# A change to a kernel

A Trainium2 kernel in Tile. Each change is traced through the code before it is run; then its result is given, and at the end why.

## The inputs

From the reference program:

~~~python
D_MODEL = 1024
BATCH = 1
SEQ = 2048
DEPTH = 1
DEC_BATCH = 1
DEC_SEQ = 4096
PAST_LEN = 128
D_MIX = D_MODEL
CHUNK = 128
A_HEADS = 4
A_WIDTH = 3 * D_MIX // 8
A_HEAD_DIM = A_WIDTH // A_HEADS
POOL_WINDOWS = (2, 4, 8, 16)
B_GROUPS = len(POOL_WINDOWS)
B_WIDTH = 3 * D_MIX // 8
B_GROUP_DIM = B_WIDTH // B_GROUPS
C_GROUPS = 4
C_WIDTH = D_MIX - A_WIDTH - B_WIDTH
C_GROUP_DIM = C_WIDTH // C_GROUPS
SPLIT_WIDTHS = (A_WIDTH, A_WIDTH, A_WIDTH, B_WIDTH, B_WIDTH, C_WIDTH, C_WIDTH)
IN_WIDTH = sum(SPLIT_WIDTHS)
EPS = 1e-6
kernel_name = "hybrid_sgu_pool_fourier_encoder"
_drawn_inputs = setup_inputs
def setup_inputs(seed: int = 0) -> dict:
    key = jax.random.key(seed)
    ks = jax.random.split(key, 14)
    f32 = jnp.float32
    nrm = lambda k, shape, s: (jax.random.normal(k, shape, f32) * s)
    return {
        "x_prompt": nrm(ks[0], (BATCH, SEQ, D_MODEL), 1.0),
        "x_sample": nrm(ks[1], (DEC_BATCH, DEC_SEQ, D_MODEL), 1.0),
        "pre_norm_g": 1.0 + nrm(ks[2], (DEPTH, D_MODEL), 0.05),
        "w_in": nrm(ks[3], (DEPTH, D_MODEL, IN_WIDTH), D_MODEL ** -0.5),
        "a_ln_g": 1.0 + nrm(ks[4], (DEPTH, A_WIDTH), 0.05),
        "a_ln_b": nrm(ks[5], (DEPTH, A_WIDTH), 0.02),
        "a_w_s": nrm(ks[6], (DEPTH, A_HEADS, CHUNK, CHUNK), CHUNK ** -0.5),
        "a_b_s": 1.0 + nrm(ks[7], (DEPTH, A_HEADS, CHUNK), 0.1),
        "b_w": nrm(ks[8], (DEPTH, B_GROUPS, B_GROUP_DIM, B_GROUP_DIM), B_GROUP_DIM ** -0.5),
        "b_scale": 1.0 + nrm(ks[9], (DEPTH, B_WIDTH), 0.1),
        "c_w": nrm(ks[10], (DEPTH, C_GROUPS, C_GROUP_DIM, C_GROUP_DIM), C_GROUP_DIM ** -0.5),
        "w_out": nrm(ks[11], (DEPTH, D_MIX, D_MODEL), D_MIX ** -0.5),
        "post_norm_g": 1.0 + nrm(ks[12], (DEPTH, D_MODEL), 0.05),
    }
def setup_inputs(seed=0):
    import zlib
    import numpy as np
    out = dict(_drawn_inputs(seed))
    spreads = {}
    factors = {'a_ln_g': 3.569, 'a_ln_b': 7.547}
    for name, (base, spread) in spreads.items():
        noise = np.random.default_rng([zlib.crc32(name.encode()), seed]).standard_normal(out[name].shape)
        drawn = base * np.exp(spread * noise) if base else spread * noise
        out[name] = __import__('jax').numpy.asarray(drawn.astype(out[name].dtype))
    for name, factor in factors.items():
        out[name] = (out[name] * factor).astype(out[name].dtype)
    return out
~~~

## The kernel

This version passes the check below. Parts that the changes do not touch are left out, as marked.

~~~python
import math
from contextlib import ExitStack
import numpy as np
import concourse.bass as bass
import concourse.tile as tile
from concourse import mybir
from concourse._compat import with_exitstack
F32 = mybir.dt.float32
F32R = mybir.dt.float32r
AF = mybir.ActivationFunctionType
ALU = mybir.AluOpType
P = 128
D = 1024
NK = D // P
TB = 512
NCH = TB // P
HB = TB // 2
SB = 2 * TB
SEQS = (4096, 2048)
# ... lines 20 to 24 left out
POOL_ORDER = np.concatenate([np.arange(256), np.arange(288, 384), np.arange(256, 288)])
# ... lines 26 to 59 left out
):
# ... lines 61 to 71 left out
    w0g, wpa, e0, rpool, e1 = pool("w0g", 2), pool("wpa", 12), pool("e0", 1), pool("rpool", 1), pool("e0b", 1)
# ... lines 73 to 75 left out
        return psum.tile(list(shape), F32, tag="ps", name=name)
# ... lines 77 to 107 left out
    def split(src, hi, lo, pool_lo=False):
        last_cast[0] = nc.scalar.copy(hi, src)
        return (nc.gpsimd if pool_lo else nc.vector).tensor_sub(lo, src, hi.bitcast(F32))
    def mm3(ps, lh, ll, rh, rl, first, last):
        nc.tensor.matmul(ps, lh, rh, start=first, stop=False, skip_group_check=True)
        nc.tensor.matmul(ps, lh, rl, start=False, stop=False, skip_group_check=True)
        last_product[0] = nc.tensor.matmul(ps, ll, rh, start=False, stop=last, skip_group_check=True)
    ORDER = ("P1", "P2", "X1", "X2", "Y1", "X3", "Y2")
# ... lines 116 to 122 stand in the diff
        eng.tensor_sub(b22, b22, b11)
        eng.tensor_sub(b21, b21, b22)
    def operands(quads, s1, make, order, sum_engines, prepare=None, store=None):
        a11, a12, a21, a22 = quads
        e = sum_engines
        src = {"P1": a11, "P2": a12, "X1": a11, "X2": a21, "Y1": s1, "X3": a22, "Y2": a12}
        for m in order:
            if m == "P1":
                if prepare:
                    prepare(0)
                op = make(a11, m)
# ... lines 134 to 139 left out
                if store:
                    store("Y1", s1)
                yield op
                continue
            elif m == "X1" and order[0] == "P1":
                e[1].tensor_sub(a11, s1, a11)
                if store:
                    store("X1", a11)
            elif m == "X2":
                e[2].tensor_sub(a21, a22, a11)
                if store:
                    store("X2", a21)
            elif m == "Y1":
                e[3].tensor_sub(a12, a12, a11)
                if store:
                    store("Y2", a12)
            yield make(src[m], m)
    last_split = [None]
    def make_operand(name, pool_lo=()):
        def make(src, m):
            hi = hpool.tile([P, 4, HB], F32R, tag="h", name=f"{name}_{m}h")
            lo = hpool.tile([P, 4, HB], F32R, tag="h", name=f"{name}_{m}l")
            last_split[0] = split(src.rearrange("p (k t) -> p k t", k=4), hi, lo, m in pool_lo)
            return hi, lo
        return make
    class Pair:
        def __init__(self, w, name, sb_pool, bufs=3):
# ... lines 167 to 197 left out
    def run_wide(pairs, m, op, c11, c12, c21, c22, f11=None, f21=None, s1=None):
        f21, s1 = f21 or nc.scalar.copy, s1 or c11
        pss = [pr.product(m, op) for pr in pairs]
        for t, ps in enumerate(pss):
# ... lines 202 to 217 left out
    fpool = mpool = mtpool = None
    def ftile(name, shape, dt=F32):
        return fpool.tile(list(shape), dt, tag="f", name=name, bufs=7)
    o_d, zz_d = [], []
    for s, S in enumerate(SEQS):
        o_d.append({})
        zz_d.append({S: z_d[s]})
        L = S
# ... lines 226 to 249 left out
    def square_piece(b, xs, a, i, eng):
# ... lines 251 to 253 left out
        src = xs[2 * a + i // 2][:, (i % 2) * 2 * HB : (i % 2 + 1) * 2 * HB]
# ... lines 255 to 265 left out
        ps = bank(f"pss{name}", (P, NCH))[:, :n]
# ... lines 267 to 270 left out
    def rstd_rows(name, ps, more=None):
# ... lines 272 to 280 left out
    def row_squares(b):
        ss = e0.tile([P, 2 * NCH], F32, tag="ss8", name=f"ss8_{b}", bufs=2)
        for c in range(NCH):
# ... lines 284 to 286 left out
            for h in range(2):
                half = t[:, h * TB : (h + 1) * TB]
# ... lines 289 to 294 left out
        ps = bank(f"prb{b}")
# ... lines 296 to 305 left out
    def keep_operand(b):
        def store(m, t):
            nc.sync.dma_start(op_d[b, OUT_ORDER.index(m)], t)
        return store
    def normaliser(b, xs, rbc):
        def normalise(q, ks=range(4)):
            a, kh = q // 2, q % 2
            for k in ks:
                sl = slice(k * HB, (k + 1) * HB)
# ... lines 315 to 321 left out
    def row_tile(name):
        return rpool.tile([P, D], F32, tag="wrow", name=name, bufs=2)
# ... lines 324 to 362 left out
        ps = bank(f"pfc{m}").rearrange("p (k c) -> p k c", k=4)
# ... lines 364 to 373 left out
        for part in weight_parts(m, fold_fourier(m)):
# ... lines 375 to 381 left out
    def split_low(part, eng=nc.vector):
        eng.tensor_sub(part[2], part[0], part[1].bitcast(F32))
    class Chunks:
        def __init__(self, c, name):
            self.c, self.name, self.ps = c, name, {}
        def product(self, m, op):
# ... lines 388 to 393 left out
            sl = slice(self.c * P, (self.c + 1) * P)
# ... lines 395 to 399 left out
    class Block:
# ... lines 401 to 412 left out
        def steps(self, m, op):
# ... lines 414 to 423 left out
        def after(self, m):
            for u in self.units:
                ps = u.ps[m[0]]
                if m == "P1":
                    u.s1 = u.small("s1")
                    nc.scalar.copy(u.s1, ps)
# ... lines 430 to 432 left out
                elif m == "P2":
                    nc.scalar.activation(self.vf[u.c][:, 0:192], ps[:, 0:192], AF.Gelu_apprx_tanh)
                    zt = e1.tile([P, P], F32, tag="zt", name=f"zt{u.name}", bufs=2)
                    nc.scalar.copy(zt, ps[:, 192:320])
                    s, t0 = in_seq(chunk(self.b, u.c))
                    nc.sync.dma_start(z_d[s][t0 : t0 + P, 0:P], zt)
                elif m == "X2":
                    u.u3 = u.small("u3")
                    nc.vector.tensor_add(u.u3, ps, u.s1)
                elif m == "Y1":
                    nc.vector.tensor_add(u.u3, ps, u.u3)
                    self.finish(u.u3, u.c + 2, 1)
                elif m == "X3":
# ... lines 446 to 452 left out
            lo_, hi_ = slice(0, HB), slice(HB, TB)
            if m == "P1":
                cgp.s1 = cgp.small("s1")
                nc.scalar.copy(cgp.s1, ps)
# ... lines 457 to 459 left out
            elif m == "P2":
                nc.scalar.copy(cgts[:, 0, lo_], ps)
            elif m == "X2":
                cgp.u3 = cgp.small("u3")
                nc.vector.tensor_add(cgp.u3, ps, cgp.s1)
            elif m == "Y1":
                nc.vector.tensor_add(cgts[:, 1, hi_], ps, cgp.u3)
            elif m == "X3":
                nc.vector.tensor_add(cgts[:, 0, hi_], ps, cgp.s1)
            elif m == "Y2":
                nc.vector.tensor_add(cgts[:, 1, lo_], ps, cgp.u2)
# ... lines 471 to 477 stand in the diff
        if low:
            nc.vector.tensor_sub(hl[1][:, ks], x, hl[0][:, ks].bitcast(F32))
        else:
            nc.scalar.copy(hl[0][:, ks], x)
# ... lines 482 to 490 left out
    def rest_of_weights(i):
        split_weights(("X2", "Y2", "Y1", "X3")[i])
        if i in (1, 2):
            for quads, eng in ((wv, nc.gpsimd), (cwq, nc.vector), (wcg, nc.gpsimd)):
                weight_sum(quads, i + 1, eng)
    k01, k23 = slice(0, 2), slice(2, 4)
    nblk = Block(0)
    V, G, A = nc.vector, nc.gpsimd, nc.scalar
    with tc.manual_schedule(engines={E.PE, E.DVE, E.Activation, E.Pool}):
# ... lines 500 to 502 left out
        rows = sum_rows("00", [add_rest(sqa, V)])
        rr = rstd_rows("00", rows)
# ... lines 505 to 528 left out
        steps = nblk.steps("P1", op1)
        next(steps)
        split_low(parts2[2], G)
        rows = sum_rows("01", [add_rest(sqb, V)])
# ... lines 533 to 546 left out
        steps = nblk.steps("P2", op2)
# ... lines 548 to 561 left out
        for ks, sl in ((k01, slice(0, TB)), (k23, slice(TB, 2 * TB))):
# ... lines 563 to 587 left out
    def fold_pool_weights(h):
# ... lines 589 to 597 left out
        for i in range(2):
# ... lines 599 to 602 left out
            nc.scalar.copy(o[:, 4 * i : 4 * i + 4], ps)
        for t, c, d, n in POOLED[h]:
            nc.sync.dma_start(wb_d[t].rearrange("p (k c) -> p k c", k=NK)[:, :, c : c + n], o[:, :, d : d + n])
        yield
    W_H0, W_H1 = slice(0, TB), slice(TB, 2 * TB)
    def place(name, m, i):
        return wall_d[name][OUT_ORDER.index(m)][:, i]
    def sum_weights(name, i, ra, rb):
# ... lines 611 to 618 left out
        for m, q in zip(("Y1", "X2", "X3", "X1"), quads):
            nc.sync.dma_start(place(name, m, i), q)
        yield
# ... lines 622 to 625 left out
    for b in range(NB):
        blk = nblk
        if b + 1 < NB:
            nxs = load_x(b + 1, xt, "p")
            nblk = Block(b + 1)
        for i, m in enumerate(ORDER):
            op = ready.pop(0)
            if b > 0 or i > 2:
                blk.product(m, op)
            if b == 0 and 0 < i < 4:
                rest_of_weights(i)
            if b > 0 or i > 1:
                blk.after(m)
            if i < 5:
                if b > 0 or i > 0:
                    ready.append(next(stream))
            elif b + 1 < NB:
# ... lines 643 to 649 stand in the diff
            if i == 0 and b + 1 < NB:
                nsq = row_squares(b + 1)
            if i == 2 and b + 1 < NB:
                nrbc = statistics(b + 1, nsq)
            if i in (1, 5):
                run_background(1)
        for c in range(NCH):
            nc.sync.dma_start(vn_d[chunk(b, c) // P], blk.vf[c])
        nc.scalar.activation(blk.cgts, blk.cgts, AF.Silu)
        for a in range(2):
            s, t0 = in_seq(chunk(b, 2 * a))
            nc.sync.dma_start(
                gc_d[s][:, t0 : t0 + HB].rearrange("(j p) t -> p j t", p=P), blk.cgts[:, :, a * HB : (a + 1) * HB]
# ... lines 663 to 669 left out
    wpool = {m: keep(f"w{m}", 2) for m in ("P1", "X1", "P2", "X2", "Y1", "X3", "Y2")}
# ... lines 671 to 673 left out
    fpool, mpool = pool("fpool", 1), pool("mpool", 1)
    last_pool = phase.enter_context(ExitStack())
    e1 = last_pool.enter_context(tc.tile_pool(name="e1", bufs=1, reuse_waits="tile"))
# ... lines 677 to 680 left out
    def load_operand(j):
        if j < len(todo):
            n, b, m = todo[j]
            lo = lp[j % 3].tile([P, 2, 4, HB], F32R, tag="l", name=f"{n}{b}_{m}l")
            for h in range(2):
                nc.sync.dma_start(
                    lo[:, h].bitcast(F32).rearrange("p k t -> p (k t)"), op_d[2 * b + h, OUT_ORDER.index(m)]
                )
            whole[j] = lo
    def cut_operand(j):
        if j < len(todo):
            n, b, m = todo[j]
# ... lines 693 to 699 stand in the diff
        lo, hi = (wpool[m].tile([P, 3, 4, P], F32R, tag="w", name=f"w{name}{m}{x}") for x in "lh")
        dst = lo.bitcast(F32).rearrange("p t k c -> p t (k c)")
        if name == "b" and m[0] == "P":
            src = wb_d[:, :, (W_H0, W_H1)[m == "P2"]].rearrange("t p c -> p t c")
        else:
            src = wall_d[name][OUT_ORDER.index(m)]
        nc.sync.dma_start(dst, src)
        raw[m] = lo, hi
# ... lines 708 to 715 stand in the diff
            self.load, self.pre, self.compute, self.store = load, pre, compute, store
    steps, at = [], [-2]
    def part(i, what):
        if 0 <= i < len(steps) and getattr(steps[i], what):
# ... lines 720 to 730 stand in the diff
    ws = mpool.tile([P, 4, P], F32, name="ws")
    ttab = mpool.tile([P, 3, P], F32, name="ttab")
    def table_steps():
        st = {}
        def load():
            nc.sync.dma_start(lng, ln_g)
            nc.sync.dma_start(lnb, ln_b)
            nc.sync.dma_start(ws, ws_t)
            st["bs"] = ftile("bs", (P, P))
            for h in range(4):
                nc.sync.dma_start(st["bs"][32 * h : 32 * h + 32], b_s[h].partition_broadcast(32))
        def compute():
            prs = wide_bank("G", "prs")[:, 0:P]
            for h in range(4):
                nc.tensor.matmul(prs[32 * h : 32 * h + 32], ones, ws[:, h], start=True, stop=True)
            rsum = ftile("rsum", (P, P))
            nc.scalar.copy(rsum, prs)
            for t in range(3):
                nc.vector.scalar_tensor_tensor(ttab[:, t], rsum, lnb[:, t : t + 1], st["bs"], ALU.mult, ALU.add)
        def load_mix():
            st["ab"] = ftile("cwa", (P, 2, P)), ftile("cwb", (P, 2, P))
            for t, src in zip(st["ab"], (cw_a, cw_b)):
                nc.sync.dma_start(t, src.rearrange("j p c -> p j c"))
        def compute_mix():
            for pair in range(2):
                a, b = (t[:, pair] for t in st["ab"])
                wf = mpool.tile([P, P], F32, name=f"cmf{pair}")
                wh = mpool.tile([P, 2, P], F32R, name=f"cmh{pair}")
                wl = mpool.tile([P, 2, P], F32R, name=f"cml{pair}")
                nc.vector.scalar_tensor_tensor(a, b, sgn, a, ALU.mult, ALU.add)
                nc.vector.tensor_scalar_mul(wf, a, sgn)
# ... lines 762 to 768 stand in the diff
        src = zz_d[s][L]
        nm = f"{s}_{L}_{r}"
        cos, sin = slice(0, NCOS), slice(NCOS, P)
        flat = lambda t: t.rearrange("p a g c -> p a (g c)")
        lo, hi, ol, oh = [], [], [], []
        def load():
            for i in range(2):
                for lst, j in ((lo, r + i * R), (hi, r + i * R + H)):
                    t = ftile(f"fz{nm}{i}{j}", (P, 2, 2, P))
                    nc.sync.dma_start(flat(t), quad(src, j))
                    lst.append(t)
        def compute():
            ol.extend(ftile(f"fo{nm}{i}", (P, 2, 2, P), F32R) for i in range(2))
            o = [t.bitcast(F32) for t in ol]
            for a in range(2):
                for dst, i, ch, flip in ((0, 0, cos, 0), (1, 1, cos, 0), (0, 1, sin, 0), (1, 0, sin, 1)):
                    x, y = (hi[i], lo[i]) if flip else (lo[i], hi[i])
                    nc.vector.tensor_sub(o[dst][:, a, :, ch], x[:, a, :, ch], y[:, a, :, ch])
            for i in range(2):
                nc.vector.tensor_add(lo[i], lo[i], hi[i])
                oh.append(ftile(f"fh{nm}{i}", (P, 2, 2, P), F32R))
                split(o[i], oh[i], ol[i])
            if L == 1024:
                nc.vector.tensor_sub(hi[0], lo[0], lo[1])
                nc.vector.tensor_add(lo[0], lo[0], lo[1])
        def store():
            for i in range(2):
                for x, t in enumerate((oh[i], ol[i])):
                    for g in range(2):
                        nc.sync.dma_start(o_d[s][L][r + i * R, g][:, x], t[:, :, g].bitcast(F32))
                if L > 1024:
                    nc.sync.dma_start(quad(zz_d[s][L // 2], r + i * R), flat(lo[i]))
# ... lines 801 to 807 stand in the diff
                nc.sync.dma_start(place(name, m, i), src)
        return Step(copy)
    copies = [copy_step("a", t, w2[t][:, W_H0], w2[t][:, W_H1], w2[3 + t][:, W_H1]) for t in range(3)]
    copies += [copy_step("o", k, w_o[k][:, W_H0], w_o[k + 4][:, W_H0], w_o[k + 4][:, W_H1]) for k in range(4)]
    copies += [Step(), Step(), Step()]
    T_of = {}
    def transform_steps(s, pair):
        S = SEQS[s]
        out = []
        def open_t():
            T_of[(s, pair)] = fpool.tile([P, SEQS[0] // 2 + 1], F32, tag="T", name=f"T{s}_{pair}")
        L = S
        while L >= 1024:
            out.extend(level_steps(s, L, pair, open_t if L == S else None))
# ... lines 822 to 827 stand in the diff
    def level_steps(s, L, pair, open_t):
        S = SEQS[s]
        c, R, M = S // L, L // 512, L // 4
        N = max(M // 2, 256)
        mats = {4096: m4, 2048: m2, 1024: m1}[L]
        nm = f"{s}_{L}_{pair}"
# ... lines 834 to 836 left out
        def load(r, es):
            if 0 in es:
                ops[r] = ftile(f"o{nm}{r}", (P, 2, 2, P), F32R)
                nc.sync.dma_start(ops[r].bitcast(F32), o_d[s][L][r, pair])
            if wide:
                m = mtpool.tile([P, 2, N], F32R, tag="mt", name=f"mt{nm}{r}{es[0]}")
                nc.sync.dma_start(m.bitcast(F32), mats[r, :, es[0]])
                ms[r, es[0]] = m[:, 0], m[:, 1]
            else:
                m = mtpool.tile([P, 2, 2, N], F32R, tag="mt", name=f"mt{nm}{r}")
                nc.sync.dma_start(m.bitcast(F32), mats[r])
                ms.update({(r, e): (m[:, e, 0], m[:, e, 1]) for e in range(2)})
        def compute(r, es):
            if r == 0 and 0 in es:
                pss.extend(wide_bank("G", f"pd{nm}{e}") for e in range(2 if split_eo else 1))
# ... lines 852 to 857 left out
        def finish():
            if open_t:
                open_t()
            T = T_of[(s, pair)]
            Q = M // 4
            if split_eo:
                pe, po = pss
                ev = ftile(f"ev{nm}", (P, N))
                eg = ftile(f"eg{nm}", (P, N))
                nc.scalar.copy(ev, pe[:, :N])
                nc.scalar.activation(eg, pe[:, :N], AF.Copy, scale=sgn)
                E_, O_ = slice(0, Q), slice(Q, 2 * Q)
# ... lines 870 to 888 left out
    def base_step(s, pair, which):
        S = SEQS[s]
        tab, n, k0, step = ((t512, P, S // 512, S // 256), (t256, P + 1, 0, S // 256))[which]
        nm = f"{s}_{pair}_{which}"
        st = {}
        def load():
            st["o"] = ftile(f"ob{nm}", (P, 2, P))
            nc.sync.dma_start(st["o"], o_d[s][512][which][:, :, pair * P : pair * P + P])
            for trig in range(2):
                st[trig] = ftile(f"tab{nm}{trig}", (P, 2, n))
                nc.sync.dma_start(st[trig], tab[trig])
        def compute():
            T = T_of[(s, pair)]
            pc, psn = wide_bank("G", f"pbc{nm}"), wide_bank("G", f"pbs{nm}")
            for trig, ps in enumerate((pc, psn)):
                for e in range(2):
                    nc.tensor.matmul(ps[:, :n], st["o"][:, e], st[trig][:, e], start=e == 0, stop=e == 1)
            m = ftile(f"bm{nm}", (P, n))
            nc.scalar.activation(m, pc[:, :n], AF.Copy, scale=mcos)
# ... lines 908 to 910 left out
        return Step(compute, load)
    def mix_steps(s, pair, kb):
        S = SEQS[s]
        scale = 1.0 / math.sqrt(S)
        nm = f"{s}_{pair}_{kb}"
        rows = slice(pair * P, pair * P + P)
        skip = 1 if kb == 0 else 0
        n = TB - skip
        spans = ((0, TB, slice(kb * TB, (kb + 1) * TB)), (skip, n, slice(S - (kb + 1) * TB + 1, S - (kb + 1) * TB + 1 + n)))
        st = {}
        def prepare():
            T = T_of[(s, pair)]
            for d in range(2):
                st[d] = ftile(f"gm{nm}{d}", (P, TB))
                nc.sync.dma_start(st[d][:, : spans[d][1]], gc_d[s][rows, spans[d][2]])
            src = T[:, kb * TB : (kb + 1) * TB]
            st["h"], st["l"] = ftile(f"th{nm}", (P, TB), F32R), ftile(f"tl{nm}", (P, TB), F32R)
            nc.scalar.activation(src, src, AF.Copy, scale=scale)
            split(src, st["h"], st["l"])
        def compute():
            wf, wh, wl = cmix[pair]
            for d in range(2):
                ps = wide_bank("G", f"pmx{nm}{d}")
                mm3(ps, wh[:, d], wl[:, d], st["h"], st["l"], True, True)
                g = st[d]
                if d == 0:
                    nc.vector.tensor_mul(g, g, ps)
                else:
                    nc.vector.tensor_mul(g[:, :n], g[:, :n], ps[:, skip:][:, ::-1])
        def store():
# ... lines 941 to 964 stand in the diff
            steps.extend(transform_steps(s, pair))
    stores, tail = [], []
    def flush(lst):
# ... lines 968 to 977 stand in the diff
        cut_operand(j + 1)
        op = cut.pop(j)
        ps = pairs[0].product(m, op)
# ... lines 981 to 986 stand in the diff
            f()
        for f in fill_b:
            f()
        evict(1, ps)
        beside()
        last = pairs[2].product(m, op)
        if then:
            then()
        tail.append(lambda: evict(2, last))
# ... lines 996 to 1007 left out
    zl = [edge[:, 72 + 24 * t : 96 + 24 * t] for t in range(3)]
    ends = [edge[:, 24 * t : 24 * t + 24] for t in range(3)]
    def pool_means(z, n, t, name, corr_at=None):
        V = nc.vector
        a = e1.tile([P, TB + 16], F32, tag="a", name=f"pa{name}", bufs=6)
        b = e1.tile([P, TB + 16], F32, tag="w", name=f"pb{name}", bufs=2)
        V.tensor_add(a[:, 1 : n + 16], z[:, 0 : n + 15], z[:, 1 : n + 16])
# ... lines 1015 to 1036 stand in the diff
            self.s, self.t0 = in_seq(b * SB)
# ... lines 1038 to 1043 stand in the diff
        def new_z(self, h):
            for t in range(3):
                self.z[h][t] = zt = e1.tile([P, TB + 16], F32, tag="z", name=f"zb{self.b}_{h}_{t}", bufs=5)
                if h == 1:
                    nc.scalar.copy(zt[:, 0:16], self.z[0][t][:, TB : TB + 16])
                elif self.t0 == 0:
                    nc.gpsimd.memset(zt[:, 0:16], 0.0)
                else:
                    nc.scalar.copy(zt[:, 0:16], ends[t][:, 0:16])
        def new_g(self, h):
            self.new(self.g, h, "g", 8, 6)
            if h == 0:
                for t in range(3):
                    if self.t0 == 0:
                        nc.gpsimd.memset(self.g[0][t][:, 0:8], 0.0)
                    else:
                        nc.scalar.copy(self.g[0][t][:, 0:8], ends[t][:, 16:24])
        def silu(self, h):
            for t in range(3):
                nc.scalar.activation(self.g[h][t][:, 8:], self.g[h][t][:, 8:], AF.Silu)
                if h == 0:
# ... lines 1065 to 1074 stand in the diff
        def gate(self, h):
            for t in range(3):
                y = self.pooled[h][t][:, 8 : TB + 8]
                nc.vector.tensor_mul(y, y, self.g[h][t][:, 0:TB])
                rows = slice(t * P, (t + 1) * P)
                th = self.t0 + h * TB
                if th == 0:
                    stores.append(lambda y=y, rows=rows: nc.sync.dma_start(yb_d[self.s][rows, 0 : TB - 8], y[:, 8:]))
                else:
                    stores.append(
                        lambda y=y, rows=rows: nc.sync.dma_start(yb_d[self.s][rows, th - 8 : th + TB - 8], y)
                    )
        def close_sequence(self):
            S = SEQS[self.s]
            if self.t0 + SB < S:
                return
# ... lines 1091 to 1097 stand in the diff
                )
        def evict(self, m, t, ps):
            z, g = self.z, self.g
            if m == "P1":
                nc.scalar.copy(z[0][t][:, 16:], ps)
            elif m == "X1":
                nc.scalar.copy(g[0][t][:, 8:], ps)
            elif m == "P2":
                nc.vector.tensor_add(z[0][t][:, 16:], ps, z[0][t][:, 16:])
            elif m == "X2":
                nc.scalar.copy(g[1][t][:, 8:], ps)
            elif m == "Y1":
                nc.vector.tensor_add(g[1][t][:, 8:], ps, g[1][t][:, 8:])
            elif m == "X3":
                nc.scalar.copy(z[1][t][:, 16:], ps)
            else:
                nc.vector.tensor_add(g[0][t][:, 8:], ps, g[0][t][:, 8:])
    before = None
    for b in range(NB // 2):
        blk = PoolBlock(b)
# ... lines 1118 to 1133 stand in the diff
            cuts, loads = [], []
            if b == 0 and i < 5:
                cuts.append(lambda i=i: cut_wide_weights(WIDE["b"][i + 2]))
            if b == NB // 2 - 1 and i > 0:
# ... lines 1138 to 1144 stand in the diff
            self.b = b
            self.u, self.ga, self.v, self.ln, self.pm = [None] * 2, [None] * 2, [None] * 2, [None] * 2, [None] * 2
        def new(self, tag, h):
            (self.u if tag == "u" else self.ga)[h] = [
                e1.tile([P, TB], F32, tag=f"{tag}{h}", name=f"{tag}a{self.b}_{h}_{t}", bufs=3) for t in range(3)
            ]
        def load_v(self, h):
            n = 2 * self.b + h
            self.v[h] = []
            for c in range(NCH):
                t = e1.tile([P, 384], F32, tag="v", name=f"vn{n}_{c}", bufs=8)
                nc.sync.dma_start(t, vn_d[n * NCH + c])
                self.v[h].append(t)
        def stats(self, h, cs):
            if cs[0] == 0:
                w = e1.tile([P, 176], F32, tag="lnst", name=f"lnst{self.b}_{h}")
# ... lines 1161 to 1164 left out
            st, mv, va, rv, nb = self.ln[h]
            for c in cs:
                for hd in range(4):
                    j = c * 4 + hd
                    nc.vector.bn_stats(st[:, j], self.v[h][c][:, 96 * hd : 96 * hd + 96])
                    nc.vector.bn_aggr(mv[:, j], st[:, j])
# ... lines 1171 to 1173 left out
        def normalise(self, h):
            st, mv, va, rv, nb = self.ln[h]
            nc.vector.scalar_tensor_tensor(nb, mv[:, :, 0], -1.0, rv, ALU.mult, ALU.mult)
            for c in range(NCH):
                for hd in range(4):
                    j = c * 4 + hd
                    v_ = self.v[h][c][:, 96 * hd : 96 * hd + 96]
                    nc.scalar.activation(v_, v_, AF.Identity, bias=nb[:, j : j + 1], scale=rv[:, j : j + 1])
        def mix(self, h):
            self.pm[h] = []
            for t in range(3):
                pm = wide_bank("BA"[h], f"pm{self.b}_{h}_{t}")
# ... lines 1186 to 1210 left out
        def silu(self, h):
            for t in range(3):
                nc.scalar.activation(self.ga[h][t], self.ga[h][t], AF.Silu)
        def gate(self, h):
            s, t0 = in_seq(self.b * SB + h * TB)
            for t in range(3):
                nc.vector.tensor_mul(self.u[h][t], self.u[h][t], self.ga[h][t])
                stores.append(
                    lambda u=self.u[h][t], t=t: nc.sync.dma_start(ya_d[s][t * P : (t + 1) * P, t0 : t0 + TB], u)
                )
        def evict(self, m, t, ps):
            u, ga = self.u, self.ga
            if m == "P1":
                nc.scalar.copy(u[1][t], ps)
            elif m == "X1":
                nc.scalar.copy(ga[0][t], ps)
            elif m == "P2":
                nc.vector.tensor_add(u[0][t], ps, u[1][t])
            elif m == "X2":
                nc.scalar.copy(ga[1][t], ps)
            elif m == "X3":
                nc.scalar.activation(u[1][t], ps, AF.Gelu_apprx_tanh)
            elif m == "Y1":
                nc.vector.tensor_add(ga[1][t], ps, ga[1][t])
            else:
                nc.vector.tensor_add(ga[0][t], ps, ga[0][t])
    def places():
        for m in WIDE["a"]:
            for x in "hl":
                t = wpool[m].tile([P, 3, TB], F32R, tag="w", name=f"wo{m}{x}")
                yield from (t[:, i] for i in range(3))
        for n in ("l1", "l2"):
            t = spare[n].tile([P, 4, TB], F32R, tag="l", name=f"wo{n}")
            yield from (t[:, i] for i in range(4))
        t = wpool["more"].tile([P, 6, TB], F32R, name="wo_more")
        yield from (t[:, i] for i in range(6))
    place_of = places()
    wo, wo_raw = {}, {}
    def load_out_weights(m):
        hi, lo = ([next(place_of) for _ in range(4)] for _ in range(2))
        for k in range(4):
            nc.sync.dma_start(lo[k].bitcast(F32), wall_d["o"][OUT_ORDER.index(m)][:, k])
        wo_raw[m] = hi, lo
# ... lines 1254 to 1260 stand in the diff
        t0 += (q % 2) * HB
        ts_ = slice(t0, t0 + HB)
        v1, v2 = (
            (yp if i == 2 and yp else mtpool).tile([P, 4, HB], F32, tag="mt", name=f"y{i}_{q}") for i in (1, 2)
        )
        rows = lambda ap, a, n: ap[a * P : (a + n) * P, ts_].rearrange("(k p) t -> p k t", p=P)
        nc.sync.dma_start(v1[:, 0:3], rows(ya_d[s], 0, 3))
        nc.sync.dma_start(v1[:, 3:4], rows(yb_d[s], 0, 1))
        nc.sync.dma_start(v2[:, 0:2], rows(yb_d[s], 1, 2))
        nc.sync.dma_start(v2[:, 2:4], rows(yc_d[s], 0, 2))
# ... lines 1271 to 1273 left out
    def make_y(name, pool_lo):
        def make(src, m):
            i = made[0]
            made[0] += 1
            if i % 2 == 0:
                p_, tag = yp[i // 2 % 3]
                two[0] = p_.tile([P, 2, 2, 4, P], F32R, tag=tag, name=f"{name}_{m}")
            h = two[0][:, i % 2]
            split(src, h[:, 0], h[:, 1], m in pool_lo)
            return h
        return make
    NS = NTOK // HB
    first_y = []
    def y_stream():
        for q in range(NS):
            if q == 0:
                quads = first_y
                s3 = mtpool.tile([P, 4, HB], F32, tag="mt", name="ys3_0")[:, :, 0:P]
            else:
                s3 = xtile(f"ys3_{q}").rearrange("p (k t) -> p k t", k=4)[:, :, 0:P]
            ops = operands(quads, s3, make_y(f"yo{q}", ("Y2",)), OUT_ORDER, SUMSY if q else (nc.vector,) * 4)
            for i, op in enumerate(ops):
                if q + 1 < NS and i == (0 if q else 4):
                    quads = load_y(q + 1, wpool["y"])
                yield op
    stream = y_stream()
    ready = []
    def next_y():
        ready.append(next(stream))
    prev, nxt = before, MixBlock(0)
    for b in range(NB // 2):
        blk = nxt
        pairs = [Wide(t, f"a{b}_{t}") for t in range(3)]
        fa = {
# ... lines 1308 to 1311 left out
        fb = {i: [] for i in range(7)}
        fb[6].append(lambda: blk.gate(1))
        ld = {i: [] for i in range(7)}
        ct = {i: [] for i in range(7)}
        then = {3: lambda: blk.mix(0), 5: lambda: blk.mix(1)}
        fa[2].append(lambda: blk.normalise(0))
        fa[3].append(lambda: blk.stats(1, range(2)))
        fb[3].append(lambda: blk.stats(1, range(2, 4)))
        fa[4].append(lambda: blk.normalise(1))
        if b == 0:
            ld[1].append(lambda: blk.load_v(1))
            fb[1].append(lambda: blk.stats(0, range(4)))
            ct[0].append(lambda: cut_wide_weights("X3"))
            ld[0].append(lambda: load_wide_weights("a", "Y2"))
            ct[1].append(lambda: cut_wide_weights("Y2"))
        else:
            fa[0] += [lambda p=prev: p.silu(0)]
            fb[0] += [lambda p=prev: p.gate(0), lambda: blk.stats(0, range(2))]
            ld[0].append(lambda: blk.load_v(1))
            fa[1].append(lambda: blk.stats(0, range(2, 4)))
# ... lines 1332 to 1334 left out
        else:
            for i, m in ((2, "P1"), (3, "X1"), (4, "P2"), (6, "X2")):
                ld[i].append(lambda m=m: load_out_weights(m))
                if m != "X2":
                    ct[i + 1].append(lambda m=m: cut_out_weights(m))
            ld[3].append(lambda: first_y.extend(load_y(0)))
            fb[5].append(next_y)
            fb[6].append(next_y)
        for i, m in enumerate(WIDE["a"]):
            ev = lambda t, ps, m=m, blk=blk: blk.evict(m, t, ps)
            j = 7 * (b + NB // 2) + i
            if b == 0 and i == 0:
                load_operand(j + 2)
                flush(stores)
                flush(tail)
                cut_operand(j + 1)
                op = cut.pop(j)
# ... lines 1352 to 1357 stand in the diff
                prev.gate(1)
                prev.close_sequence()
                flush(stores)
                last_pool.close()
                e1 = last_pool.enter_context(tc.tile_pool(name="e1c", bufs=1, reuse_waits="tile"))
                blk.new("u", 1)
                blk.load_v(0)
# ... lines 1365 to 1369 left out
            slot(j, pairs, ev, fa[i], fb[i], ld[i], then.get(i), ct[i])
        prev = blk
    flush(tail)
    next_y()
    next_y()
    prev.silu(0)
# ... lines 1376 to 1382 stand in the diff
    xpool, e3, e3b = pool("xpool3", 3), pool("e3", 1), pool("e3b", 1)
# ... lines 1384 to 1389 stand in the diff
        s, t0 = where(q // 2)
        t0 += (q % 2) * HB
        xsrc = (x_sample, x_prompt)[s]
        osrc = (out_sample, out_prompt)[s]
        cc = [e3.tile([P, D], F32, tag="cc", name=f"cc{q}_{c}", bufs=3) for c in range(2)]
        ss = e3.tile([P, 4], F32, tag="ss", name=f"ss{q}", bufs=2)
        ps = {}
        def square(src, j):
            junk = e3.tile([P, TB], F32, tag="junk", name=f"junk{q}_{j}")
            nc.scalar.activation(junk, src, AF.Square, accum_out=ss[:, j : j + 1])
        def rstd(c):
            ms = e3.tile([P, 1], F32, tag="oms", name=f"oms{q}_{c}", bufs=2)
            j = 2 * c
            nc.vector.tensor_scalar(ms, ss[:, j : j + 1], ss[:, j + 1 : j + 2], D * EPS, ALU.add, ALU.add)
            rr = e3.tile([P, 1], F32, tag="orr", name=f"orr{q}_{c}", bufs=2)
            nc.gpsimd.tensor_tensor(rr, ms, mhalf[:, 0:1], ALU.pow)
            return rr
        for i, m in enumerate(OUT_ORDER):
            op = ready.pop(0)
            if i == 2:
# ... lines 1410 to 1413 left out
                for c in range(2):
                    t = e3b.tile([P, D], F32, tag="xr", name=f"xr{q}_{c}", bufs=2)
# ... lines 1416 to 1424 left out
            if m == "P1":
                s1 = e3.tile([P, TB], F32, tag="s1", name=f"s1o{q}")
                nc.scalar.copy(s1, pa)
# ... lines 1428 to 1447 left out
            if q < NS - 1:
                if m in ("X3", "Y2"):
                    c = 1 if m == "X3" else 0
                    rr = rstd(c)
                    for j, hs in ((0, h0), (1, h1)):
                        src = ps["P"] if (c == 0 and j == 0) else cc[c][:, hs]
# ... lines 1454 to 1479 left out
def _odd_matrix(L, halves):
# ... lines 1481 to 1486 left out
    hi = _round12(a)
    lo = _round12(a - hi)
# ... lines 1489 to 1529 left out
def _layout(inp):
# ... lines 1531 to 1548 left out
    rows = np.concatenate([perm(wo[:384].T).T, wo[384:768][POOL_ORDER], wo[768:]])
# ... lines 1550 to 1561 left out
    for pair in range(2):
# ... lines 1563 to 1598 left out
~~~

## The check

Each version is built for the chip and then run in the instruction-level simulator with its race detector on. The run must end, and the outputs must be finite and agree with the reference within bounds. A version can fail by a data race, a semaphore race, a deadlock, NaN or inf, wrong values, a read of memory that it has not written, or a refusal by the build. The simulator fills memory that was never written with NaN and refuses most reads of bytes that still belong to an earlier tile. Tile gives a tile its slot at its first write; tiles of one tag take their slots in the order in which the code first writes them, while other ready work may be reordered; a deadlock over slots is found when the kernel is built. The race detector takes semaphore waits and drains, with what follows from them, as order. Queue order serves between TensorE's matmuls and transposes, except in the row-tile case below; on another engine it does not order a compute instruction's write after an earlier compute instruction's read, whatever the distance. It also counts as data races, when nothing orders them, two engines on one PSUM bank and 32-partition quadrant, reads included; two matmuls from different row tiles of one tiling mode into one bank and quadrant; and two Pool instructions in which different Q7 cores both read or both write the same 16 partitions, the cores being counted from each operand's start partition. A wait on an engine's compute instruction covers its earlier compute instructions. Most reads of SBUF or PSUM bytes last written under another tensor's name are refused, padding included.

## Change 1, to the kernel above

~~~diff
--- before.py
+++ after.py
@@ -116,7 +116,7 @@
     OUT_ORDER = ("P1", "X1", "P2", "X2", "Y1", "X3", "Y2")
     PREP = (2, 1, 3)
     SUMSY = (nc.vector, nc.gpsimd, nc.gpsimd, nc.gpsimd)
-    SUMS0 = (nc.gpsimd, nc.vector, nc.gpsimd, nc.gpsimd)
+    SUMS0 = (nc.vector,) * 4
     def weight_sums(b11, b12, b21, b22, eng):
         eng.tensor_sub(b11, b12, b11)
         eng.tensor_sub(b12, b22, b12)
@@ -471,7 +471,7 @@
     E = mybir.EngineType
     sq, rbc, ready = [None, None], [None, None], []
     norm = normaliser(0, xs, rbc)
-    make = make_operand("p0", ("X2", "X3"))
+    make = make_operand("p0")
     s1 = rpool.tile([P, 1024], F32, tag="s3", name="s3_0")
     def part_operand(src, hl, ks, low):
         x = src.rearrange("p (k t) -> p k t", k=4)[:, ks]
@@ -643,7 +643,7 @@
                 if i == 5:
                     xs = nxs
                     stream = operands(
-                        nxs, rpool.tile([P, 1024], F32, tag="s3", name=f"s3_{b + 1}"), make_operand(f"p{b + 1}", ("X2", "X3")),
+                        nxs, rpool.tile([P, 1024], F32, tag="s3", name=f"s3_{b + 1}"), make_operand(f"p{b + 1}"),
                         ORDER, SUMS0, normaliser(b + 1, nxs, nrbc), keep_operand(b + 1),
                     )
                 ready.append(next(stream))
@@ -693,7 +693,7 @@
             lo = whole.pop(j)
             hi = hp[j % 2].tile([P, 2, 4, HB], F32R, tag="h", name=f"{n}{b}_{m}h")
             for h in range(2):
-                split(lo[:, h].bitcast(F32), hi[:, h], lo[:, h], h == 1)
+                split(lo[:, h].bitcast(F32), hi[:, h], lo[:, h])
             cut[j] = hi, lo
     wts, raw = {}, {}
     def load_wide_weights(name, m):
@@ -708,8 +708,7 @@
     def cut_wide_weights(m):
         lo, hi = raw.pop(m)
         nc.scalar.copy(hi, lo.bitcast(F32))
-        for eng, sl in ((nc.vector, slice(0, 2)), (nc.gpsimd, slice(2, 3))):
-            eng.tensor_sub(lo[:, sl], lo[:, sl].bitcast(F32), hi[:, sl].bitcast(F32))
+        nc.vector.tensor_sub(lo, lo.bitcast(F32), hi.bitcast(F32))
         wts[m] = [(hi[:, t], lo[:, t]) for t in range(3)]
     class Step:
         def __init__(self, compute=None, load=None, pre=None, store=None):
@@ -720,11 +719,11 @@
             getattr(steps[i], what)()
     def beside():
         i = at[0]
-        if i <= len(steps):
-            part(i - 1, "store")
+        if i <= len(steps) + 1:
+            part(i - 2, "store")
             part(i + 2, "load")
             part(i, "compute")
-            part(i + 1, "pre")
+            part(i + 2, "pre")
             at[0] += 1
     lng = mpool.tile([P, 3], F32, name="lng")
     lnb = mpool.tile([P, 3], F32, name="lnb")
@@ -762,7 +761,7 @@
                 split(wf, wh[:, 0], wl[:, 0])
                 split(a, wh[:, 1], wl[:, 1])
                 cmix.append((wf, wh, wl))
-        return [Step(compute, load), Step(compute_mix, load_mix), Step(), Step()]
+        return [Step(), Step(), Step(compute, load), Step(compute_mix, load_mix), Step(), Step()]
     cmix = []
     def fold_steps(s, L, r):
         R, H = L // 1024, L // 512
@@ -801,7 +800,7 @@
             if L == 1024:
                 nc.sync.dma_start(o_d[s][512][0], flat(hi[0]))
                 nc.sync.dma_start(o_d[s][512][1], flat(lo[0]))
-        return [Step(load), copies.pop(0), Step(compute), Step(store)]
+        return [Step(load), copies.pop(0), Step(compute, store=store), Step()]
     def copy_step(name, i, p1, p2, y2):
         def copy():
             for m, src in (("P1", p1), ("P2", p2), ("Y2", y2)):
@@ -822,6 +821,7 @@
             L //= 2
         for which in range(2):
             out.append(base_step(s, pair, which))
+        out.append(Step())
         for kb in range(S // 2 // TB):
             out.extend(mix_steps(s, pair, kb))
         return out
@@ -941,24 +941,25 @@
             for d in range(2):
                 nc.sync.dma_start(yc_d[s][rows, spans[d][2]], st[d][:, : spans[d][1]])
         def load_ny():
-            st["g"] = ftile(f"gny{nm}", (P, 1))
+            st["g"] = fpool.tile([P, 1], F32, tag="n", name=f"gny{nm}", bufs=4)
             nc.sync.dma_start(st["g"], gc_d[s][rows, S // 2 : S // 2 + 1])
+        def prepare_ny():
+            st["c"] = fpool.tile([P, 1], F32, tag="n", name=f"cny{nm}", bufs=4)
+            nc.scalar.activation(st["c"], T_of[(s, pair)][:, S // 2 : S // 2 + 1], AF.Copy, scale=scale)
         def compute_ny():
-            col_ = ftile(f"cny{nm}", (P, 1))
-            nc.scalar.activation(col_, T_of[(s, pair)][:, S // 2 : S // 2 + 1], AF.Copy, scale=scale)
             ps = wide_bank("G", f"pny{nm}")
-            nc.tensor.matmul(ps[:, 0:1], cmix[pair][0], col_, start=True, stop=True)
+            nc.tensor.matmul(ps[:, 0:1], cmix[pair][0], st["c"], start=True, stop=True)
             nc.vector.tensor_mul(st["g"], st["g"], ps[:, 0:1])
         def store_ny():
             nc.sync.dma_start(yc_d[s][rows, S // 2 : S // 2 + 1], st["g"])
         out = [Step(compute, None, prepare, store), Step()]
         if kb == S // 2 // TB - 1:
-            out[1] = Step(compute_ny, load_ny, None, store_ny)
+            out[1] = Step(compute_ny, load_ny, prepare_ny, store_ny)
         return out
     for f in ((0, 4096, 0), (0, 4096, 1), (0, 4096, 2), (0, 4096, 3), (1, 2048, 0), (1, 2048, 1),
               (0, 2048, 0), (0, 2048, 1), (1, 1024, 0), (0, 1024, 0)):
         steps.extend(fold_steps(*f))
-    steps[0:0] = table_steps()
+    steps[8:8] = table_steps()
     steps.extend([Step(), Step()])
     for s in range(2):
         for pair in range(2):
@@ -968,10 +969,11 @@
         fs, lst[:] = lst[:], []
         for f in fs:
             f()
-    def slot(j, pairs, evict, fill_a=(), fill_b=(), loads=(), then=None, cuts=()):
+    def slot(j, pairs, evict, fill_a=(), fill_b=(), loads=(), then=None, cuts=(), late=False):
         m = todo[j][2]
         load_operand(j + 2)
-        flush(stores)
+        if not late:
+            flush(stores)
         for f in loads:
             f()
         flush(tail)
@@ -981,6 +983,9 @@
         for f in fill_a:
             f()
         evict(0, ps)
+        if late:
+            done, stores[:] = stores[:late], stores[late:]
+            flush(done)
         beside()
         ps = pairs[1].product(m, op)
         for f in cuts:
@@ -1015,22 +1020,24 @@
         to = slice(8, n + 8)
         if t == 0:
             V.tensor_add(b[96:, to], a[96:, 7 : n + 7], a[96:, 9 : n + 9])
-            nc.scalar.copy(a[96:, to], b[96:, to])
+            rows, src = slice(96, P), b
         else:
             V.tensor_add(b[:, 2 : n + 15], a[:, 1 : n + 14], a[:, 3 : n + 16])
             if t == 1:
                 V.tensor_add(a[64:, to], b[64:, 6 : n + 6], b[64:, 10 : n + 10])
-                nc.scalar.copy(a[0:64, to], b[0:64, to])
+                rows, src = slice(0, 64), b
             else:
                 c = e1.tile([P, TB + 16], F32, tag="w", name=f"pc{name}", bufs=2)
                 V.tensor_add(c[:, 4 : n + 13], b[:, 2 : n + 11], b[:, 6 : n + 15])
                 V.tensor_add(a[0:96, to], c[0:96, 4 : n + 4], c[0:96, 12 : n + 12])
-                nc.scalar.copy(a[96:, to], c[96:, to])
+                rows, src = slice(96, P), c
+        nc.scalar.copy(a[rows, to], src[rows, to])
+        yield a
         if corr_at is not None:
             k, src = corr_at
             V.tensor_mul(a[:, k : k + 8], a[:, k : k + 8], corr_sb[:, 16 * t + src : 16 * t + src + 8])
         V.scalar_tensor_tensor(a[:, to], a[:, to], invw[t], z[:, to], ALU.mult, ALU.subtract)
-        return a
+        yield a
     class PoolBlock:
         def __init__(self, b):
             self.b = b
@@ -1038,6 +1045,7 @@
             self.z = [[None] * 3 for _ in range(2)]
             self.g = [[None] * 3 for _ in range(2)]
             self.pooled = [[None] * 3 for _ in range(2)]
+            self.half = {}
         def new(self, lst, h, tag, extra, bufs):
             for t in range(3):
                 lst[h][t] = e1.tile([P, TB + extra], F32, tag=tag, name=f"{tag}b{self.b}_{h}_{t}", bufs=bufs)
@@ -1065,10 +1073,13 @@
                     nc.scalar.copy(self.g[1][t][:, 0:8], self.g[0][t][:, TB : TB + 8])
                 else:
                     nc.scalar.copy(ends[t][:, 16:24], self.g[1][t][:, TB : TB + 8])
-        def means(self, h, t):
-            self.pooled[h][t] = pool_means(
+        def sums(self, h, t):
+            self.half[h, t] = pool_means(
                 self.z[h][t], TB, t, f"{self.b}_{h}_{t}", (16, 0) if self.t0 == 0 and h == 0 else None
             )
+            next(self.half[h, t])
+        def means(self, h, t):
+            self.pooled[h][t] = next(self.half[h, t])
         def keep_ends(self):
             for t in range(3):
                 nc.scalar.copy(ends[t][:, 0:16], self.z[1][t][:, TB : TB + 16])
@@ -1091,7 +1102,7 @@
             for t in range(3):
                 nc.gpsimd.memset(zl[t][:, 16:24], 0.0)
                 nc.gpsimd.tensor_copy(zl[t][:, 0:16], ends[t][:, 0:16])
-                a = pool_means(zl[t], 8, t, f"{self.b}_{t}l", (8, 8))
+                *_, a = pool_means(zl[t], 8, t, f"{self.b}_{t}l", (8, 8))
                 nc.vector.tensor_mul(a[:, 8:16], a[:, 8:16], ends[t][:, 16:24])
                 stores.append(
                     lambda a=a, t=t: nc.sync.dma_start(yb_d[self.s][t * P : (t + 1) * P, S - 8 : S], a[:, 8:16])
@@ -1118,16 +1129,18 @@
         pairs = [Wide(t, f"b{b}_{t}") for t in range(3)]
         p = before
         means = lambda who, h, t: lambda: who.means(h, t)
+        sums = lambda who, h, t: lambda: who.sums(h, t)
         fa = {
             0: [lambda: blk.new_z(0)], 1: [lambda: blk.new_g(0)], 2: [],
-            3: [lambda: blk.new_g(1), means(blk, 0, 0)], 4: [means(blk, 0, 2)],
-            5: [lambda: blk.new_z(1), lambda: blk.silu(1)], 6: [blk.keep_ends, means(blk, 1, 0)],
+            3: [lambda: blk.new_g(1), sums(blk, 0, 0)], 4: [sums(blk, 0, 2), means(blk, 0, 1)],
+            5: [lambda: blk.new_z(1), lambda: blk.silu(1)], 6: [blk.keep_ends, sums(blk, 1, 0)],
         }
         fb = {i: [] for i in range(7)}
-        fb[3], fb[6] = [means(blk, 0, 1)], [means(blk, 1, 1)]
+        fb[3], fb[6] = ([sums(blk, h, 1), means(blk, h, 0)] for h in range(2))
+        fb[4] = [means(blk, 0, 2)]
         if p:
-            fa[0] += [lambda: p.silu(0), lambda: p.means(1, 2)]
-            fb[0] += [lambda: p.gate(0)]
+            fa[0] += [lambda: p.sums(1, 2), lambda: p.means(1, 1), lambda: p.silu(0)]
+            fb[0] += [lambda: p.means(1, 2), lambda: p.gate(0)]
             fa[1] += [lambda: p.gate(1)]
             fa[2] += [p.close_sequence]
         for i, m in enumerate(WIDE["b"]):
@@ -1138,7 +1151,7 @@
                 loads.append(lambda i=i: load_wide_weights("a", WIDE["b"][i - 1]))
                 if i > 1:
                     cuts.append(lambda i=i: cut_wide_weights(WIDE["b"][i - 2]))
-            slot(7 * b + i, pairs, lambda t, ps, m=m, blk=blk: blk.evict(m, t, ps), fa[i], fb[i], loads, None, cuts)
+            slot(7 * b + i, pairs, lambda t, ps, m=m, blk=blk: blk.evict(m, t, ps), fa[i], fb[i], loads, None, cuts, 3)
         before = blk
     class MixBlock:
         def __init__(self, b):
@@ -1254,7 +1267,7 @@
     def cut_out_weights(m):
         hi, lo = wo_raw.pop(m)
         for k in range(4):
-            split(lo[k].bitcast(F32), hi[k], lo[k], k % 2 == 1)
+            split(lo[k].bitcast(F32), hi[k], lo[k])
         wo[m] = list(zip(hi, lo))
     def load_y(q, yp=None):
         s, t0 = where(q // 2)
@@ -1352,6 +1365,8 @@
                 pss = [pr.product(m, op) for pr in pairs]
                 for f in (*ld[0], *ct[0]):
                     f()
+                prev.means(1, 1)
+                prev.sums(1, 2)
                 prev.silu(0)
                 prev.means(1, 2)
                 prev.gate(0)
@@ -1376,7 +1391,7 @@
     prev.gate(0)
     flush(stores)
     cut_out_weights("X2")
-    assert at[0] > len(steps)
+    assert at[0] > len(steps) + 1
     by_hand.close()
     phase.close()
     wpool["more"], wpool["y"] = pool("wmore", 1), pool("ypool", 2)
@@ -1384,6 +1399,8 @@
     for m in ("Y1", "X3", "Y2"):
         load_out_weights(m)
         cut_out_weights(m)
+        if m == "Y1":
+            next_y()
     pgb = e3b.tile([P, D], F32, name="pgb")
     h0, h1 = slice(0, TB), slice(TB, D)
     for q in range(NS):
~~~

### Trace

1. Hunks in order.
- `SUMS0`, `make_operand` (block 0 and stream), `cut_operand`, `cut_wide_weights` and `cut_out_weights` move subtractions from Pool to DVE.
- `beside`: store goes from `i - 1` to `i - 2`, pre from `i + 1` to `i + 2`, bound and assert rise by one.
- `table_steps`: six steps, inserted at 8 instead of 0.
- `fold_steps`: `store` becomes the store part of the compute step.
- `transform_steps`: an empty step before the mixes.
- ny: tag `"n"`, 4 slots of [P,1], and a new `prepare_ny`.
- `slot`: `late` delays stores, three per slot.
- `pool_means` becomes a generator, cut into `sums` and `means`.
- One more `next_y()` in the tail.

2. Engine moves. `nc.vector.tensor_sub(lo, lo.bitcast(F32), hi.bitcast(F32))` covers [P,3,4,P] in place; the old pieces had the same rank. Both inputs are in SBUF at partition 0, so the differing-quadrant hang the Trainium skill describes for VectorE does not arise. Output and first input coincide exactly, not by a partial shift. `e[1]`, `e[2]`, `e[3]` index a four-tuple. Tile's dependencies follow operands, so the moves need no hand wait. What uses `last_split` is left out.

3. Folds. Fold k not displaced: load at 4k, copy 4k+1, compute 4k+2, store at i = 4k+4. Fold 0 stores at 4, and fold 1 loads at 4. Inside `beside`, `part(i - 2, "store")` precedes `part(i, "compute")`, so store comes first in program order. Eight `f` tiles share 7 slots: `hi[0]` (or `hi[1]` for L = 1024) dies before the second `oh` is written. After that the releases come from stores and, for `lo[1]` of L = 1024, from a DVE add, all issued before the next loads.

4. Does a deeper level read z before it is written? Fold (0,4096,3) is the fourth; its store falls three folds before (0,2048,0) loads. (0,1024,0) follows (0,2048,1) with one fold between. The final fold now sits at 42 to 45: compute 44, store at i = 46. The transform begins at 48, whose load part is also at i = 46, after the store. Closed by the two spacers and the order inside `beside`.

5. Tables. Indices 8 to 13: load at i = 8, after fold 1's store (step 6); `load_mix` at 9; compute 10; `compute_mix` 11. They take `bs`, `cwa`, `cwb`, `rsum`: four `f` slots, while the next fold loads at 14. Both `beside` calls of a slot count, so this is about slot 6. `ttab` is used by the mix blocks from slot 42, and `cmix` from the mix steps past 48. The ten folds still pop seven copies and three blanks. The "a" copies now run at 1, 5 and 15, long before slot 36 loads those weights.

6. Mix prepare two ahead. Let the first mix be m: base steps at m-3 and m-2, spacer m-1. At i = m-2, `compute` of base 1 runs, then `pre` of m. So T is complete before `nc.scalar.activation(src, src, AF.Copy, scale=scale)`. In a middle trip t: store(t-2), compute(t), pre(t+2). Live then are two `gm` of t awaiting store; `th` and `tl` of t end in compute(t). Four new tiles plus two make six of seven; every release they wait on is emitted earlier. No cycle.

7. ny at e, its mix at e-1. At i = e-2, `load_ny` writes `st["g"]` and then `prepare_ny` writes `st["c"]`, in tag order. It reads column S//2, which no `kb` slice rescales. The next T is opened in a later step, so T's single slot waits only on earlier readers. `compute_ny` finds `st["c"]` written. Its store falls at e+2; for the last, e = len-1, so i = len+1, allowed by `i <= len(steps) + 1`.

8. Does the assert hold? The list grows by 2 + 4 = 6 and the bound by one. Two `beside` calls over about 84 slots give about 166. The folds, tables, spacers, bases and mixes make 40+6+2+8+4+24 = 84. Levels are partly left out; at one step per (r, e) for L = 4096 and one per r elsewhere, the `finish` steps not counted, they come near 56, leaving room. The exact count cannot be seen.

9. Generators. `rows, src` are used by the copy before the first yield, and `k, src = corr_at` rebinds only after it. Row splits equal the old ones: 96 up from b, 0 to 64 from b, 96 up from c. Each `means` has its `sums` before it: (0,0) 3a/3b, (0,1) 3b/4a, (0,2) 4a/4b, (1,0) 6a/6b, (1,1) 6b/next 0a, (1,2) next 0a/0b. `gate(0)` at 0b and `gate(1)` at 1a come after. The hand-written slot calls `means(1, 1)`, `sums(1, 2)`, `means(1, 2)` in a valid order. `*_, a` exhausts the generator.

10. Tag `z`, 5 slots. At the next `new_z(0)`, z[1][1] and z[1][2] are still live, because `means(1, 1)` and `sums(1, 2)` follow it. Three new tiles plus two make exactly 5. z[1][0] was released by `means(1, 0)` in 6b, ahead in program order, so the write that takes its slot waits only on earlier work. In `new_z(1)` all `means(0, t)` precede (4b at latest). It fits with nothing to spare.

11. Tag `a`, 6 slots, with late stores. Through next 0a: a(0,*) and a(1,*) fill six. `gate(0)`'s three stores go out in slot 1 after `evict(0, ps)`. In slot 2, `close_sequence` takes three more: the freed a(0,*). Then slot 2 sends a(1,*), slot 3 sends the closing three. `sums(0,0)` in 3a and `sums(0,1)` in 3b take slots from a(1,*), and 4a the last. Each release is issued before its taker. In the hand slot, `close_sequence` precedes `flush(stores)`, but the stores of `gate(0)` and `gate(1)`, which come first in it, depend only on earlier gates, and SP is not blocked by the new tiles ahead of them, so no cycle forms. The lambdas hold `y`, `rows` and a per-call `th`, so delay does not change addresses.

12. Tag `w`, 2 slots: t = 2 takes b and c after earlier ACT copies, all earlier in program. No loop.

13. Fifth `next_y()`. Index 4 triggers `load_y(q + 1, wpool["y"])`; that pool is assigned before the loop. ya, yb, yc are stored by then. The operand opens `yp[2]`, the third pair. How the main loop appends to `ready`, and so whether the end still counts out, is left out; the printed lines show no conflict.

14. Weighing. No printed line gives a race, stale read or changed arithmetic. The riskiest new access is `new_z(0)` with two old z tiles live, closed by `means(1, 0)` in `fb[6]` freeing the fifth slot. The residual risk is the unseen step count and the unseen `ready` guard. The forecast is a pass.

Verdict before the run: it passes the check (chance of passing: 82 in 100).

### Result

The version passed the check. It also gave the right result on a Trainium2 chip.

## Why change 1 passed

A near version deadlocked:

~~~text
DeadlockException: Deadlock detected!
Tile cwa_5993 (needed by I-5995, InstDMACopy from kernel.py::752) is waiting for a slot of tag 'f' of pool 'fpool' (bufs=7); all of that tag's slots are held by bs_5952, fh0_4096_10_5968, fh0_4096_11_5972, fo0_4096_10_5957, fo0_4096_11_5958, fz0_4096_101_5870, fz0_4096_115_5874.
If the tiles on a line above must be live at the same time, raise bufs= for their tag or give some of them another tag.
  line 1611, in kernel: with tile.TileContext(nc, schedule_with_timeline_sim=True) as tc:
~~~

From that version to this one:

~~~diff
--- before.py
+++ after.py
@@ -762,5 +762,5 @@
                 split(a, wh[:, 1], wl[:, 1])
                 cmix.append((wf, wh, wl))
-        return [Step(compute, load), Step(compute_mix, load_mix), Step(), Step()]
+        return [Step(), Step(), Step(compute, load), Step(compute_mix, load_mix), Step(), Step()]
     cmix = []
     def fold_steps(s, L, r):
~~~

The easiest place to break is tag `f` of `fpool`, seven slots, where the tables meet fold 1. Fold 1 computes at step 6 and `part(i - 2, "store")` stores at `i = 8`. Until then six slots are held: two `fo`, two `fh` and the two `lo` tiles.

The line that keeps it right is `return [Step(), Step(), Step(compute, load), Step(compute_mix, load_mix), Step(), Step()]`. Inserted by `steps[8:8]`, its `load` is step 10 and runs at `i = 8`, after the store in the same `beside`. `load_mix` follows at `i = 9`.

The near version has no two leading steps. `load` then runs at `i = 6` and takes `bs`; `load_mix` runs at `i = 7`, one call before the store. The message names exactly this: `cwa_5993` waits, and the seven holders are `bs`, two `fh0_4096_1…`, two `fo0_4096_1…`, and `fz0_4096_101` and `fz0_4096_115`, fold 1's `lo` tiles.

The releasing stores are `nc.sync.dma_start` calls written after the `cwa` load, itself on `nc.sync`, so the load likely blocks them. The slot rule comes from the message; the order comes from the code.

The trace in hindsight. Step 5 decided it: "load at i = 8, after fold 1's store", with step 3's account of the seven slots. Recounted, the table's `load` is step 10 and fold 1's store is at 6 + 2 = 8, stored first. Step 5 did not say what an earlier load would do.

Step 4 is false in "its store falls three folds before (0,2048,0) loads": fold (0,4096,3) stores at `i = 22` and (0,2048,0) loads at `i = 30`, eight steps, so two folds. Its conclusion stands.

Step 8 guessed 56 level steps from left-out lines, and step 13 left the `ready` count open. The pass shows that the assert held and that `ready` never ran out; it does not confirm the 56. Steps 10 and 11, on tags `z` and `a`, are borne out as well.

To carry over. When loads are rescheduled among steps that share a tag's slots, list the holders at each step. Under `manual_schedule`, check that no load needs a slot that only a store written after it, on the same issuing queue, frees.
